# A change to a kernel

A Trainium2 kernel in Tile. Each change is traced through the code before it is run; then its result is given, and at the end why.

## The inputs

From the reference program:

~~~python
D_MODEL = 1024
BATCH = 1
SEQ = 512
DEPTH = 2
HEAD_DIM = 64
N_HEADS = D_MODEL // HEAD_DIM
SB_HEADS = N_HEADS // 2
NSA_HEADS = N_HEADS - SB_HEADS
NSA_KV_GROUPS = 2
FOX_HEADS = N_HEADS
CMP_LEN = 32
CMP_STRIDE = 16
SEL_LEN = 64
SEL_TOP = 16
WINDOW = 512
N_BRANCH = 3
Q_BLOCK = 128
ROPE_THETA = 500000.0
ROT_DIM = HEAD_DIM // 4
D_FF = 256 * ((8 * D_MODEL // 3 + 255) // 256)
CONV_WIDTH = 3
NORM_EPS = 1e-6
N_EVEN = (DEPTH + 1) // 2
N_ODD = DEPTH // 2
SB_W = SB_HEADS * HEAD_DIM
NSA_QW = NSA_HEADS * HEAD_DIM
NSA_KVW = NSA_KV_GROUPS * HEAD_DIM
EVEN_SPLITS = (SB_W, SB_W, SB_W, NSA_QW) + (NSA_KVW,) * 6 + (NSA_HEADS * N_BRANCH,)
EVEN_IN = sum(EVEN_SPLITS)
FOX_W = FOX_HEADS * HEAD_DIM
ODD_SPLITS = (FOX_W, FOX_W, FOX_W, FOX_HEADS)
ODD_IN = sum(ODD_SPLITS)
kernel_name = 'hybrid_stickbreak_nsa_fox_convffn'
_drawn_inputs = setup_inputs
def setup_inputs(seed: int = 0) -> dict:
    key = jax.random.key(seed)
    k = jax.random.split(key, 17)
    def nrm(kk, shape, scale):
        return jax.random.normal(kk, shape, jnp.float32) * scale
    d = D_MODEL
    lc = CMP_LEN * HEAD_DIM
    return {
        'x': nrm(k[0], (BATCH, SEQ, d), 1.0),
        'attn_norm': 1.0 + nrm(k[1], (DEPTH, d), 0.02),
        'ffn_norm': 1.0 + nrm(k[2], (DEPTH, d), 0.02),
        'ev_w_in': nrm(k[3], (N_EVEN, d, EVEN_IN), d ** -0.5),
        'ev_cmp_pos_k': nrm(k[4], (N_EVEN, CMP_LEN, HEAD_DIM), 0.2),
        'ev_cmp_pos_v': nrm(k[5], (N_EVEN, CMP_LEN, HEAD_DIM), 0.2),
        'ev_cmp_w_k': nrm(k[6], (N_EVEN, lc, HEAD_DIM), lc ** -0.5),
        'ev_cmp_w_v': nrm(k[7], (N_EVEN, lc, HEAD_DIM), lc ** -0.5),
        'ev_w_out': nrm(k[8], (N_EVEN, SB_W + NSA_QW, d), (SB_W + NSA_QW) ** -0.5),
        'od_w_in': nrm(k[9], (N_ODD, d, ODD_IN), d ** -0.5),
        'od_b_f': 2.0 + nrm(k[10], (N_ODD, FOX_HEADS), 0.5),
        'od_w_out': nrm(k[11], (N_ODD, FOX_W, d), FOX_W ** -0.5),
        'ffn_w_in': nrm(k[12], (DEPTH, d, 2 * D_FF), d ** -0.5),
        'ffn_conv_w': nrm(k[13], (DEPTH, CONV_WIDTH, D_FF), CONV_WIDTH ** -0.5),
        'ffn_conv_b': nrm(k[14], (DEPTH, D_FF), 0.02),
        'ffn_w_out': nrm(k[15], (DEPTH, D_FF, d), D_FF ** -0.5),
        'final_norm': 1.0 + nrm(k[16], (d,), 0.02),
    }
def setup_inputs(seed=0):
    import zlib
    import numpy as np
    out = dict(_drawn_inputs(seed))
    spreads = {}
    factors = {'attn_norm': 3.165,
     'ffn_norm': 2.782,
     'ev_cmp_pos_k': 8.0,
     'ffn_conv_b': 4.187,
     'final_norm': 2.864}
    for name, (base, spread) in spreads.items():
        noise = np.random.default_rng([zlib.crc32(name.encode()), seed]).standard_normal(out[name].shape)
        drawn = base * np.exp(spread * noise) if base else spread * noise
        out[name] = jnp.asarray(drawn.astype(out[name].dtype))
    for name, factor in factors.items():
        out[name] = (out[name] * factor).astype(out[name].dtype)
    return out
~~~

## The kernel

This version passes the check below. Parts that the changes do not touch are left out, as marked.

~~~python
# ... lines 1 to 3 stand in the diff
import concourse.tile as tile
from concourse import mybir
from concourse._compat import with_exitstack
F32 = mybir.dt.float32
F32R = mybir.dt.float32r
BF = mybir.dt.bfloat16
AF = mybir.ActivationFunctionType
ALU = mybir.AluOpType
AX = mybir.AxisListType
PSUM = bass.MemoryType.PSUM
P = 128
SEQ = 512
# ... lines 16 to 18 left out
NB = SEQ // P
NEG = -1.0e30
# ... lines 21 to 27 stand in the diff
        self.q = []
    def add(self, *gens):
        self.q.extend([g, False] for g in gens)
# ... lines 31 to 47 left out
    def get(self, d, key):
        while key not in d:
            self.step(1)
        return d[key]
class Ordered:
    def __init__(self, tc, engine, on, dma=False):
        self.tc, self.engine, self.on, self.dma = tc, engine, on, dma
# ... lines 55 to 67 left out
        self.prio, self.take, self.give, self.lat = prio, take, give, lat
        self.end = None
class Plan:
    LAG = 0.08
    def __init__(self, begin, wait, **bufs):
        self.bufs = {n: [0.0] * b for n, b in bufs.items()}
        self.free = dict(begin)
        self.wait = wait
        self.jobs = []
    def add(self, eng, cost, fn, *deps, prio=5.0, take=(), give=(), lat=0.0):
        j = Job(eng, cost, fn, [d for d in deps if d is not None], prio, take, give, lat)
        self.jobs.append(j)
        return j
    def _when(self, j):
        t = self.free[j.eng]
        for d in j.deps:
            if d.end is None:
                return None
            if d.eng != j.eng:
# ... lines 87 to 96 stand in the diff
            best = None
            ready = {}
            for j in self.jobs:
                t = self._when(j)
                if t is not None:
                    ready.setdefault(j.eng, []).append((t, j))
            assert ready, "the plan is stuck"
            for r in ready.values():
                t0 = min(t for t, _ in r)
                t, j = min((x for x in r if x[0] <= t0 + self.wait.get(x[1].eng, 0.03)), key=lambda x: x[1].prio)
# ... lines 107 to 118 left out
def trunk(ctx, tc, A):
    nc = tc.nc
    inorder = [False]
    pe, act, dve, pool, sp = [Ordered(tc, e, inorder, e is nc.sync)
# ... lines 123 to 125 left out
    xp = EP(tc.tile_pool(name="xp", bufs=1))
    wp = EP(tc.tile_pool(name="wp", bufs=2))
# ... lines 128 to 133 stand in the diff
        return s_banks()[:, 0]
    def table(last=None):
        if last is None:
# ... lines 137 to 162 left out
    def load_consts(pool0):
        maskb.append(pool0.tile([P, 2, 2, P], BF, name="maskb"))
# ... lines 165 to 170 left out
        ps = pp.tile([P, SEQ], F32, tag="t", bufs=1, name="t")
# ... lines 172 to 176 left out
    def weights(src, shape, alloc=None, pieces=1):
        w = wp.tile(shape, F32, tag="wraw", bufs=2, name="wraw")
        h, l = alloc(shape) if alloc is not None else weight_parts(shape)
# ... lines 180 to 186 left out
        dve.tensor_sub(l, w, h.bitcast(F32))
        return h, l
# ... lines 189 to 195 stand in the diff
            mm(ps, h[:, k], XL[k], False, k == NK - 1)
            if k == NK - 1:
                use(ps)
            yield
    def vgroup(srcs, n, use, allocs=(None, None)):
        ws = [weights(s, [P, NK // 2, n], a) for s, a in zip(srcs, allocs)]
# ... lines 202 to 208 stand in the diff
                mm(o, XH[k][:, t], h[:, k % 4], k == 0, False)
                mm(o, XH[k][:, t], l[:, k % 4], False, False)
# ... lines 211 to 240 left out
        act.activation(u, ss, AF.Ln, bias=eps, scale=1.0 / D)
        act.activation(r, u, AF.Exp, scale=-0.5)
# ... lines 243 to 245 left out
    def finish(fp, src, oh, ol):
# ... lines 247 to 272 left out
        def scale(b, cs):
# ... lines 274 to 285 left out
        sqs = {}
        added = []
# ... lines 288 to 294 stand in the diff
                sqs[m, b] = square(m, b, ps)
                if b and m == ms[0]:
                    norm(0)
                elif b and m < ms[3]:
                    with tc.issue_after(added[-1]):
                        scale(0, {ms[1]: range(0, 3), ms[2]: range(3, 5)}[m])
        with tc.issue_after(added[-1]):
            norm(1)
            scale(0, range(5, NK))
            scale(1, range(NK))
    def norm_stats(tok):
        st = s_banks()
        ps, ps2 = st[:, 0], st[:, 1]
# ... lines 308 to 313 left out
    def evac(qp, ps, scale, tag, bufs):
# ... lines 315 to 317 left out
        else:
            dve.scalar_tensor_tensor(f, ps, scale, rstd, op0=ALU.mult, op1=ALU.mult)
        return f
    def put_v(vt, h0, nh, tb, ps, c0):
        src = ps[:, c0:c0 + nh * 64].rearrange("p (h d) -> p h d", d=64)
        act.activation(vt[:, h0:h0 + nh, tb], src, AF.Copy, scale=rtok[:, tb:tb + 1])
    HALF = (slice(0, 64), slice(64, 128))
    SM = [None]
    class Mixer:
# ... lines 327 to 332 stand in the diff
            def load():
                box["w"] = wp.tile(shape, F32, tag="wraw", bufs=2, name="wraw")
                w = box["w"] if split is None else box["w"].rearrange("p (m k) c -> p m k c", k=split)
# ... lines 336 to 339 left out
            a = self.plan.add("SP", 0.35, load, self.prev_load, prio=p, take=("wraw",), lat=3.3)
            b = self.plan.add("ACT", 0.19 + 0.00085 * n, hi, a, prio=p, take=(token,))
            c = self.plan.add("DVE", 0.16 + 0.00104 * n, lambda: dve.tensor_sub(box["l"], box["w"], box["h"].bitcast(F32)),
                              b, prio=p, give=("wraw",))
            self.prev_load = a
            return box, c
        def dense(self, w, k0, n, mv, after=(), end=True):
            box, j = {}, None
# ... lines 348 to 354 stand in the diff
                    mm(box["ps"], h, xl, False, k == n - 1)
                j = self.plan.add("PE", 0.69, step, w[1], j, *(after if k == 0 else ()), prio=100 + self.seq,
# ... lines 357 to 360 left out
        def evac(self, bj, scale, tag, bufs, token=None):
            b, j = bj
            box = {}
            def fn():
                box["f"] = evac(self.qp, b["ps"], scale, tag, bufs)
            return box, self.plan.add("DVE", 0.69, fn, j, prio=1, give=("mm",), take=(token,) if token else ())
        def values(self, srcs, n, places, out, more=None):
            ws = [self.weights(a, [P, NK // 2, n], *p) for a, p in zip(srcs, places)]
            last, j = None, None
            for tb in range(NB):
                t = slice(tb * P, tb * P + P)
                box = {}
# ... lines 373 to 379 stand in the diff
                            mm(o, XH[c][:, t], h[:, c % 4], c == 0, False)
                            mm(o, XH[c][:, t], l[:, c % 4], False, False)
                            mm(o, XL[c][:, t], h[:, c % 4], False, c == NK - 1)
                    end = tb == NB - 1
                    j = self.plan.add("PE", 0.73, step, ws[0][1], ws[1][1], j, prio=100 + self.seq, take=("mm",) if k == 0 else (),
                                      give=(places[k // 4][1],) if end and k % 4 == 2 else ())
                last = self.plan.add("ACT", 0.48, lambda tb=tb, box=box: put_v(out(tb), 0, 4, tb, box["ps"], 0), j, last,
                                     prio=1, give=() if more else ("mm",), take=("vt",) if tb == 0 and "vt" in self.plan.bufs else ())
                if more:
                    last = more(tb, box, last)
            return last
        def project(self, A_wo, ms, a, n, OH, OL, after, use=None):
# ... lines 392 to 396 left out
                j = self.plan.add("DVE", 0.69, lambda m=m, b=b: dve.tensor_add(X[m], X[m], b["ps"]), j, prio=1, give=("mm",))
                if use is not None:
                    use(m, j)
        def feed(self, m, layer, j):
# ... lines 401 to 407 left out
            def add():
                if m == 0:
                    pool.tensor_copy(ACC[0], box["sq"])
                else:
                    pool.tensor_add(ACC[0], ACC[0], box["sq"])
            def scaled():
                XH[m] = xp.tile([P, SEQ], F32R, tag=f"xh{m}", name=f"xh{m}")
                XL[m] = xp.tile([P, SEQ], F32R, tag=f"xl{m}", name=f"xl{m}")
                act.activation(XH[m], X[m], AF.Copy, scale=g)
            a = self.plan.add("ACT", 0.73, scaled, j, prio=4)
            self.plan.add("DVE", 0.75, lambda: dve.scalar_tensor_tensor(XL[m], X[m], g, XH[m].bitcast(F32), op0=ALU.mult, op1=ALU.subtract),
                          a, prio=4)
            a = self.plan.add("ACT", 0.62, square, j, prio=4.5, take=("sq",))
            self.plan.add("POOL", 1.35, add, a, prio=4, give=("sq",))
        def pair(self, n, q, k, vt, vh, done=None, sb=False, bias=None, gate=None, gj=None, cmp=None, o=None, first=True, last=True,
                 give=()):
            plan, B = self.plan, {}
# ... lines 425 to 451 stand in the diff
                        return B["lt", ii][:, :, 0:w2]
                    def ev(ii=ii, off=off, w2=w2):
                        return B["e"][:, :, off:off + w2]
                    def a1(ii=ii, w2=w2, lv=lv):
                        B["lt", ii] = self.ap.tile([P, 2, SEQ], F32, tag="lt", bufs=2, name="lt")
                        act.activation(lv(), B["s", ii][:, :, 0:w2], AF.Abs)
                    c = 0.2 + 0.00083 * 2 * w2
                    d = 0.15 + 0.00104 * 2 * w2
                    j = plan.add("ACT", c, a1, j, prio=2 + u, take=("lt",))
                    j = plan.add("ACT", c, lambda lv=lv: act.activation(lv(), lv(), AF.Exp, scale=-1.0), j, prio=2 + u)
                    j = plan.add("ACT", c, lambda lv=lv: act.activation(lv(), lv(), AF.Ln, bias=1.0), j, prio=2 + u)
                    j = plan.add("DVE", d, lambda lv=lv, ii=ii, w2=w2: dve.scalar_tensor_tensor(
                        lv(), B["s", ii][:, :, 0:w2], 0.0, lv(), op0=ALU.max, op1=ALU.add), j, prio=2 + u)
                    for i in ii:
                        for hd in range(2):
                            def scan(i=i, hd=hd, off=off, lv=lv, ev=ev):
                                c = EOFF[i] - off
                                ei, li = ev()[:, hd, c:c + P * (i + 1)], lv()[:, hd, c:c + P * (i + 1)]
                                dve.tensor_tensor_scan(ei[:, ::-1], li[:, ::-1], li[:, ::-1], 0.0, op0=ALU.add, op1=ALU.bypass)
                            fin = (i, hd) == (ii[-1], 1)
                            j = plan.add("DVE", 0.15 + 0.00206 * P * (i + 1), scan, j, prio=2 + u, give=("lt",) if fin else ())
                    j = plan.add("DVE", d, lambda ii=ii, w2=w2, ev=ev: dve.tensor_sub(ev(), B["s", ii][:, :, 0:w2], ev()), j,
                                 prio=2 + u, give=("s",))
                    j = plan.add("ACT", c, lambda ev=ev: act.activation(ev(), ev(), AF.Exp), j, prio=2 + u)
                    for i in ii:
                        for hd in range(2):
                            ex[i, hd] = j
                    continue
                es = {}
                for i in reversed(ii):
                    w, c = P * (i + 1), EOFF[i] - off
                    for hd in range(2):
# ... lines 484 to 490 stand in the diff
                            act.activation(ei, ei, AF.Exp, bias=B["nm"][:, hd, i:i + 1], scale=-1.0, accum_out=B["dn"][:, hd, i:i + 1])
# ... lines 492 to 518 stand in the diff
                    if g == 0:
                        B["ph"] = self.ap.tile([P, 2560], F32, tag="ph", bufs=2, name="ph")
                    ps = B["t", g] = pp.tile([P, SEQ], F32, tag="t", bufs=1, name="t")
                    for hd, jb in TGRP[g]:
                        for i in range(jb, NB):
                            c = POFF[hd][jb] - 512 * g + (i - jb) * P
                            pe.transpose(ps[:, c:c + P], B["e"][:, hd, EOFF[i] + jb * P:EOFF[i] + jb * P + P], ident)
                need = [ex[i, hd] for hd, jb in TGRP[g] for i in range(jb, NB)]
                j = plan.add("PE", 0.42, T, *need, tj[0] if tj else None, prio=20 + u + 0.001 * g,
# ... lines 528 to 533 stand in the diff
                need = need + [self.cmp_transpose(cmp, cs, u)]
            def V():
                if o is None or "o" not in o:
                    B["o"] = pp.tile([P, SEQ], F32, tag="o", bufs=1, name="o")
                    if o is not None:
                        o["o"] = B["o"]
                        for b in range(2):
                            mm(B["o"], cmp["vz"]["vz"][:, b], cmp["pc"], b == 0, False)
                else:
                    B["o"] = o["o"]
                v = vt[0]()
                for jb in (0, 1, 3, 2):
                    w = SEQ - jb * P
                    for hd, r in enumerate(HALF):
                        p0 = POFF[hd][jb]
                        mm(B["o"][r, jb * P:SEQ], v[:, vh + hd, jb], B["ph"][:, p0:p0 + w], first and jb == 0, last and jb == 2)
            j = plan.add("PE", 2.4 + (0.64 if cmp else 0), V, vt[1], self.prev_v, *need, *([cmp["vz"]["job"]] if cmp else ()), prio=10 + u,
                         take=("o",) if first or cmp else (), give=("ph", "pc") if cmp else ("ph",))
            self.prev_v = j
            if done is None:
                return j
            ob = {}
            def oh():
                ob["h"], ob["l"] = done()
# ... lines 558 to 568 stand in the diff
            def d1():
                c["s"] = SM[0].tile(shape, F32, tag="cs", bufs=1, name="cs")
                c["m"] = SM[0].tile([P, NB, 2], F32, tag="cmx", bufs=1, name="cmx")
                z = c["ps"][:, 0:256].rearrange("p (t h c) -> p t h c", h=2, c=32)
                dve.tensor_tensor(c["s"], z, c["cm"].unsqueeze(2).to_broadcast(shape), op=ALU.add)
            def d2():
                dve.tensor_reduce(c["m"], c["s"], axis=AX.X, op=ALU.max)
                dve.tensor_tensor(c["s"], c["s"], c["m"].unsqueeze(3).to_broadcast(shape), op=ALU.subtract)
            def d3():
                m = c["m"]
                dve.tensor_reduce(m, c["s"], axis=AX.X, op=ALU.add)
                dve.reciprocal(m, m)
# ... lines 581 to 588 stand in the diff
        def cmp_transpose(self, c, ready, u):
            plan = self.plan
            def T():
                c["pt"] = pp.tile([P, SEQ], F32, tag="t", bufs=1, name="t")
                for i in range(NB):
# ... lines 594 to 597 left out
            j = plan.add("PE", 0.45, T, ready, prio=21 + u, take=("t", "pc"), give=("cs",))
            j = plan.add("ACT", 0.6, hi, j, prio=1)
            return plan.add("DVE", 0.7, lambda: dve.tensor_sub(c["pc"][64:128], c["pt"][0:64], c["pc"][0:64].bitcast(F32)), j,
                            prio=1, give=("t",))
    def proj(m, srcs, o, use=None):
        ws = [(weights(src, [P, kn, P]), kn) for src, kn in srcs]
# ... lines 604 to 610 stand in the diff
                mm(ps, h[:, kk], oh[k], k == 0, False)
                mm(ps, l[:, kk], oh[k], False, False)
                mm(ps, h[:, kk], ol[k], False, k == n - 1)
                k += 1
                if k == n:
                    dve.tensor_add(X[m], X[m], ps)
                    if use is not None:
                        use(m)
                yield
    def layer0():
        with ExitStack() as es:
# ... lines 622 to 624 left out
            sm = SM[0] = es.enter_context(tc.tile_pool(name="sm0", bufs=1))
            rc = c0.tile([P, SEQ], F32, tag="rc", name="rc")
            rs = c0.tile([P, SEQ], F32, tag="rs", name="rs")
            OH = [c0.tile([P, SEQ], F32R, name=f"oh{c}") for c in range(4)]
            OL = [c0.tile([P, SEQ], F32R, name=f"ol{c}") for c in range(4)]
# ... lines 630 to 637 left out
            gate = sm.tile([P, 3, 8, NB], F32, name="gate")
# ... lines 639 to 729 left out
            def rope(fj, give=()):
# ... lines 731 to 738 left out
                def turn():
# ... lines 740 to 742 left out
                return f, plan.add("DVE", 0.7, lambda: dve.tensor_add(f["f"], f["f"], b["s"]), t, prio=1, give=("swp", *give))
            def values(key, g, n, places=((v_own, "vw"), (None, "w")), more=None):
                tag = "vn" if key == "n" else "vt" + "AB"[key]
                def out(tb):
                    if tb == 0:
                        VT[key] = ap.tile([P, 4, NB, 64], F32, tag=tag, bufs=1, name="vt")
                    return VT[key]
                a = A[f"wv0_{g}"]
                return M.values([a[0], a[1]], n, places, out, more)
# ... lines 752 to 759 left out
            def blocks(key):
# ... lines 761 to 769 left out
                w2 = plan.add("SP", 0.35, lambda: sp.dma_start(b["wc"], A["wc" + key]), w, prio=2, lat=3.5)
# ... lines 771 to 778 left out
                        def add(g=g, half=half):
                            v = b["t2"][:, g, half * 16:half * 16 + 496]
                            v = v.rearrange("p (c r two) -> p r c two", r=8, two=2)[:, :, :, 0]
                            pb = b["pt"][:, half * 8:half * 8 + 8].unsqueeze(2).to_broadcast([P, 8, 31])
                            dve.tensor_add(b["gt"][:, half * 8:half * 8 + 8, g], v, pb)
                        j = plan.add("DVE", 0.58, add, *ds, j, prio=1.8)
                return b, plan.add("DVE", 0.0, lambda: None, j, w2, prio=1)
            def compressed_keys():
# ... lines 787 to 793 stand in the diff
                    r["kc"] = sm.tile([64, 2, 31], F32, name="kc")
                    r["kf"] = r["kc"].rearrange("p g c -> p (g c)")
                    dve.tensor_copy(r["kf"], r["ps"][0:64, 0:62])
                def zeros():
                    r["ks"] = sm.tile([64, 62], F32, name="ks")
                    pool.memset(r["ks"], 0.0)
                    r["bd"] = sm.tile([P, 2, 32], F32, name="bd")
                    pool.memset(r["bd"], 0.0)
# ... lines 802 to 804 left out
                def turn():
# ... lines 806 to 810 left out
                j = plan.add("PE", 3.2, products, j, prio=40, take=("mm",), give=("xa", "xb"))
                j = plan.add("DVE", 0.21, take, j, prio=1, give=("mm",))
                ds = [plan.add("SP", 0.35, lambda a=a, c=c: sp.dma_start(r["ks"][a:a + 8], r["kf"][c:c + 8]), j, z, prio=0, lat=1.6)
                      for a, c in ((0, 8), (8, 0))]
                j = plan.add("DVE", 0.63, turn, *ds, tb, prio=1)
                ds = [plan.add("SP", 0.35, lambda g=g: sp.dma_start(r["bd"][g * 64:g * 64 + 64, g, 0:31], r["kc"][:, g]), j, prio=0, lat=2.0)
                      for g in range(2)]
                r["job"] = plan.add("SP", 0.0, lambda: None, *ds, prio=0)
                return r
            def compressed_values():
# ... lines 821 to 827 stand in the diff
                    r["vc"] = sm.tile([64, 2, 64], F32R, name="vc")
                    act.copy(r["vc"][0:62, 0], r["ps"][0:62, 0:64])
# ... lines 830 to 832 left out
                z = plan.add("POOL", 0.3, zeros, prio=3)
                j = pj = plan.add("PE", 2.0, products, j, prio=40, take=("mm",), give=("xa", "xb"))
                j = plan.add("ACT", 0.21, hi, j, prio=1)
                j = plan.add("DVE", 0.21, lambda: dve.tensor_sub(r["vc"][0:62, 1], r["ps"][0:62, 0:64], r["vc"][0:62, 0].bitcast(F32)), j,
                             prio=1, give=("mm",))
# ... lines 838 to 858 left out
            gj = plan.add("DVE", 1.25, make_gates, vn, prio=1)
# ... lines 860 to 865 left out
            order = [("q", 2), ("q", 3), ("p", 0), ("p", 2), ("p", 4)]
            for p in range(4):
                oj[p] = M.pair(p, *SB[p], (lambda p=p: VT[p // 2], v1 if p > 1 else v0), 2 * (p % 2), lambda p=p: o_tiles(p),
                               sb=True, give=("q", "k"))
# ... lines 870 to 875 left out
            for p in range(4):
                c = dict(p=p, bd=ck, vz=cvz, cm=cm, cv=cv, gate=gate, gj=gj)
                o = {}
                for b, key in ((1, ks), (2, kw)):
                    oj[4 + p] = M.pair(4 + 2 * p + b - 1, nq[p], key, (lambda: VT["n"], vn), 2 * (b - 1), (lambda p=p: o_tiles(4 + p)) if b == 2 else None,
                                       gate=gate[:, b, 2 * p:2 * p + 2], gj=gj, cmp=c if b == 1 else None, o=o, first=False, last=b == 2,
# ... lines 882 to 894 left out
    def ffn(layer, nl, final):
        H = NK // 2
        W = SEQ // 2
        LO, HI = slice(0, W), slice(W, SEQ)
        with ExitStack() as es:
            fp = es.enter_context(tc.tile_pool(name=f"fp{layer}", bufs=2))
# ... lines 901 to 907 left out
            B = {n: [fp.tile([P, H, w], F32R, tag=f"{n}{x}", bufs=1, name=f"{n}{x}") for x in "hl"]
# ... lines 909 to 915 left out
                return add("DVE", 0.16 + 0.00104 * n, lambda: dve.tensor_sub(l(), x(), h().bitcast(F32)), j, prio=prio, give=give)
            def gate(c, box, *deps):
# ... lines 918 to 931 left out
                j = add("DVE", 0.69, lambda: dve.tensor_mul(box["b"], box["b"], box["t"]), *deps, prio=p, give=("tt",))
# ... lines 933 to 936 left out
                GJ[c] = add("DVE", 0.69, lambda: dve.tensor_sub(GL[c], box["b"], GH[c].bitcast(F32)), j, prio=p, give=("b",))
# ... lines 938 to 953 left out
                j = add("DVE", 0.69, lambda: dve.tensor_mul(ps["u"], r, r), j, prio=0)
                j = add("DVE", 0.75, lambda: dve.scalar_tensor_tensor(ps["u"], ps["t"], -0.5, ps["u"], op0=ALU.mult, op1=ALU.mult), j, prio=0)
                yield add("DVE", 0.75, lambda: dve.scalar_tensor_tensor(r, ps["u"], 1.5, r, op0=ALU.add, op1=ALU.mult), j, prio=0,
                          give=("sq", "sq"))
            nj = norm()
            next(nj)
            def plain(c, root):
                box = {}
                ps = []
                for u in range(2):
                    w = M.weights(A["wfi"][layer, 2 * c + u], [P, NK, P]) if c else (dict(h=first[u][0], l=first[u][1]), None)
                    lastu = (c, u) == (PLAIN - 1, 1)
                    bx, j = {}, None
# ... lines 967 to 973 stand in the diff
                            mm(bx["ps"], h, XL[k], False, k == NK - 1)
                        give = (("w",) if k == NK - 1 else ()) + (("slot",) if lastu else ())
                        j = add("PE", 0.685, step, w[1], j, prio=100 + c, take=("mm",) if k == 0 else (), give=give)
                        if (c, u, k) == (0, 0, NK - 2):
                            root.append(next(nj))
                    ps.append((bx, j))
# ... lines 980 to 996 left out
                        x["d1"], x["d3"] = g_tile("gl", F32), g_tile("gl", F32)
# ... lines 998 to 1001 left out
                s1 = add(e, cost, lambda: eng.tensor_sub(x["d1"][:, LO], x[k][:, LO], x[k][:, HI]), j, prio=p)
                s2 = add(e, cost, lambda: eng.tensor_add(x["d1"][:, HI], x[k + H][:, HI], x["d1"][:, LO]), s1, prio=p)
# ... lines 1004 to 1011 left out
            order = [None] * 3
            count = [0]
            def seven(c):
                w, box, sm, sj = [None] * 4, {}, {}, {}
                n0 = c * 0.001
                def load(u, pool_, tag):
# ... lines 1018 to 1038 left out
                    pj[n] = add("DVE", 0.69, lambda: dve.tensor_sub(parts[n][1], x(), parts[n][0].bitcast(F32)), j, prio=1.2 + n0, give=give)
# ... lines 1040 to 1084 left out
                v = take("DVE", 0.42, lambda: dve.tensor_sub(bv(HI), bv(LO), box[2]), j, u, give=("s",))
                j = product(3, "p4", "b22", "o")
                c12 = take("DVE", 0.42, lambda: dve.tensor_sub(av(HI), box[3], bv(HI)), j, v, give=("o",))
# ... lines 1088 to 1090 left out
                c11 = take("DVE", 0.42, lambda: dve.tensor_add(av(LO), av(LO), box[5]), j, u, give=("t",))
                t = gate(c, box, c11, c12)
                j = product(6, "b2", "t4", "s")
                c21 = take("DVE", 0.42, lambda: dve.tensor_sub(bv(LO), bv(LO), box[6]), j, c22, give=("s",))
                gated(c, box, t, c21)
            fo = [None]
            def out(m, p, use=None):
                c0, c1 = PARTS[p]
                n = c1 - c0
                w, bx = {}, {}
                q = 1.3 + 0.01 * p + 0.001 * m
                def load():
# ... lines 1103 to 1107 left out
                j = M.prev_load = add("SP", 0.35, load, M.prev_load, prio=q, take=("wo",), lat=2.8)
                j = add("ACT", 0.19 + 0.00085 * n * P, hi, j, prio=q, take=("w",))
                wj = add("DVE", 0.16 + 0.00104 * n * P, lambda: dve.tensor_sub(w["l"], w["w"], w["h"].bitcast(F32)), j, prio=q, give=("wo",))
                j = fo[0]
# ... lines 1112 to 1118 stand in the diff
                        mm(bx["ps"], h, gl, False, k == n - 1)
                    give = (("w",) if k == n - 1 else ()) + (("g",) * n if (k, m) == (n - 1, NK - 1) else ())
                    j = add("PE", 0.685, step, wj, j, GJ[c0 + k], prio=200 + p, take=("mm",) if k == 0 else (), give=give)
                fo[0] = j
                j = add("DVE", 0.69, lambda: dve.tensor_add(X[m], X[m], bx["ps"]), j, prio=1, give=("mm",))
                if use is not None:
                    use(m, j)
            def sevens(cs):
                for c in cs:
# ... lines 1128 to 1171 left out
    def layer1():
        with ExitStack() as es:
            qp = es.enter_context(tc.tile_pool(name="qp1", bufs=2))
            ap = es.enter_context(tc.tile_pool(name="ap1", bufs=2))
            c1 = es.enter_context(tc.tile_pool(name="c1", bufs=1))
            sm = SM[0] = es.enter_context(tc.tile_pool(name="sm1", bufs=1))
            OH = [c1.tile([P, SEQ], F32R, name=f"oh{c}") for c in range(NK - 1)]
            OL = [c1.tile([P, SEQ], F32R, name=f"ol{c}") for c in range(NK - 1)]
            def o_tiles(c):
                if c == NK - 1:
                    OH.append(c1.tile([P, SEQ], F32R, tag="lf", name="oh7"))
                    OL.append(c1.tile([P, SEQ], F32R, tag="uo", name="ol7"))
# ... lines 1184 to 1222 left out
            def cums():
                ps = s_bank()
                for tb in range(NB):
                    mm(ps[0:16, tb * P:SEQ], lf[:, tb], uo[:, 0:SEQ - tb * P], tb == 0, tb == NB - 1)
                cs = wp.tile([16, SEQ], F32, tag="sq", bufs=2, name="csum")
                act.activation(cs, ps[0:16], AF.Copy, scale=-1.0)
                sp.dma_start(cd, cs)
            plan = Plan(dict(PE=0.0, ACT=-1.0, DVE=0.0, POOL=-5.0, SP=-5.0), dict(PE=0.03), wraw=2, w=2, vw=1, mm=2, s=2, t=1, o=1, e=2, ph=2, q=3, k=3, cb=2, vt=2, sq=2)
            M = Mixer(plan, qp, ap)
# ... lines 1232 to 1249 stand in the diff
                   unit(U[1], q_use(1)), unit(U[9], k_use(1)))
            fl.step(NK - 1)
            norm_stats(True)
            fl.get(VT, 0)
# ... lines 1254 to 1256 left out
            def values(g):
                def out(tb):
                    if tb == 0:
                        VT[g] = ap.tile([P, 4, NB, 64], F32, tag="vt", bufs=2, name="vt")
                    return VT[g]
                return M.values(wv(g), 256, ((v_l1, "vw"), (None, "w")), out)
# ... lines 1263 to 1297 left out
def _consts():
    f = np.float32
    inv = (f(500000.0) ** (-(np.arange(8, dtype=f) * f(2.0) / f(16)))).astype(f)
    def rope(pos):
        ang = (pos.astype(f)[:, None] * inv[None, :]).astype(f)
        c, s = np.cos(ang).astype(f), np.sin(ang).astype(f)
        C = np.ones((64, len(pos)), f)
        S = np.zeros((64, len(pos)), f)
# ... lines 1306 to 1308 left out
    C, S = rope(np.arange(SEQ))
# ... lines 1310 to 1360 left out
def kernel(**inputs):
# ... lines 1362 to 1365 left out
    A = {n: nc.dram_tensor(n, a.shape, mybir.dt.from_np(a.dtype), kind="ExternalInput").ap() for n, a in arrays.items()}
    A["out"] = nc.dram_tensor("out", (NK, P, SEQ), F32, kind="ExternalOutput").ap()
# ... lines 1368 to 1371 left out
~~~

## The check

Each version is built for the chip and then run in the instruction-level simulator with its race detector on. The run must end, and the outputs must be finite and agree with the reference within bounds. A version can fail by a data race, a semaphore race, a deadlock, NaN or inf, wrong values, a read of memory that it has not written, or a refusal by the build. The simulator fills memory that was never written with NaN and refuses most reads of bytes that still belong to an earlier tile. Tile gives a tile its slot at its first write; tiles of one tag take their slots in the order in which the code first writes them, while other ready work may be reordered; a deadlock over slots is found when the kernel is built.

## Change 1, to the kernel above

~~~diff
--- before.py
+++ after.py
@@ -1,3 +1,4 @@
+from collections import deque
 from contextlib import ExitStack
 import numpy as np
 import concourse.bass as bass
@@ -21,7 +22,9 @@
 EPS = 1e-6
 POFF = ({0: 0, 1: 512, 3: 896, 2: 1024}, {2: 1280, 0: 1536, 1: 2048, 3: 2432})
 TGRP = (((0, 0),), ((0, 1), (0, 3)), ((0, 2), (1, 2)), ((1, 0),), ((1, 1), (1, 3)))
-EOFF = [0, 128, 384, 768]
+EOFF = [256, 0, 384, 768]
+SBGRP = ((3,), (0, 2), (1,))
+SMGRP = ((1,), (3,), (0, 2))
 NPERM = [0, 4, 1, 5, 2, 6, 3, 7]
 class Fill:
     def __init__(self):
@@ -87,10 +90,11 @@
                 t = max(t, d.end + (0.25 if d.eng == "PE" else self.LAG))
             elif d.lat:
                 t = max(t, d.end + self.LAG)
-        for n in j.take:
-            if not self.bufs[n]:
+        for n in set(j.take):
+            b = sorted(self.bufs[n])[:j.take.count(n)]
+            if len(b) < j.take.count(n):
                 return None
-            t = max(t, min(self.bufs[n]) + self.LAG)
+            t = max(t, b[-1] + self.LAG)
         return t
     def run(self):
         while self.jobs:
@@ -128,6 +132,12 @@
     pp = EP(tc.tile_pool(name="pp", bufs=2, space=PSUM))
     def mm(out, l, r, st, sp_):
         pe.matmul(out, l, r, start=st, stop=sp_)
+    banks = deque(("mm0", "mm1"))
+    def mm_bank(turn=True):
+        tag = banks[0]
+        if turn:
+            banks.rotate(1)
+        return pp.tile([P, SEQ], F32, tag=tag, bufs=1, name="mm")
     def s_banks():
         return pp.tile([P, 2, SEQ], F32, tag="s", bufs=2, name="s")
     def s_bank():
@@ -189,7 +199,7 @@
     def unit(src, use, ps=None, hl=None):
         h, l = weights(src, [P, NK, P]) if hl is None else hl
         yield
-        ps = pp.tile([P, SEQ], F32, tag="mm", bufs=2, name="mm") if ps is None else ps()
+        ps = mm_bank() if ps is None else ps()
         for k in range(NK):
             mm(ps, h[:, k], XH[k], k == 0, False)
             mm(ps, l[:, k], XH[k], False, False)
@@ -202,7 +212,7 @@
         yield
         for tb in range(NB):
             t = slice(tb * P, tb * P + P)
-            ps = pp.tile([P, SEQ], F32, tag="mm", bufs=2, name="mm")
+            ps = mm_bank()
             for k in range(NK):
                 h, l = ws[k // 4]
                 o = ps[:, 0:n]
@@ -288,7 +298,7 @@
         for b in range(2):
             for m in ms:
                 tag = ("mm", "mm", "t", "o")[m - ms[0]]
-                ps = pp.tile([P, SEQ], F32, tag=tag, bufs=2 if tag == "mm" else 1, name=tag)
+                ps = mm_bank() if tag == "mm" else pp.tile([P, SEQ], F32, tag=tag, bufs=1, name=tag)
                 products(m, b, ps, range(n))
                 if m == ms[3]:
                     mm(st[:, b, 0:width[b]], ones, ACC[0][:, parts[b]], True, False)
@@ -327,6 +337,7 @@
         def __init__(self, plan, qp, ap):
             self.plan, self.qp, self.ap = plan, qp, ap
             self.seq, self.prev_load, self.prev_v = 0, None, None
+            self.copied = [None, None]
         def weights(self, src, shape, place=None, token="w", split=None):
             box, n, self.seq = {}, shape[1] * shape[2], self.seq + 1
             p = 1.2 + 0.001 * self.seq
@@ -348,7 +359,7 @@
             for k in range(n):
                 def step(k=k):
                     if k == 0:
-                        box["ps"] = pp.tile([P, SEQ], F32, tag="mm", bufs=2, name="mm")
+                        box["ps"] = mm_bank()
                     h, l, (xh, xl) = w[0]["h"][:, k0 + k], w[0]["l"][:, k0 + k], mv(k)
                     mm(box["ps"], h, xh, k == 0, False)
                     mm(box["ps"], l, xh, False, False)
@@ -373,7 +384,7 @@
                 for k in range(0, NK, 2):
                     def step(k=k, t=t, box=box):
                         if k == 0:
-                            box["ps"] = pp.tile([P, SEQ], F32, tag="mm", bufs=2, name="mm")
+                            box["ps"] = mm_bank()
                         o = box["ps"][:, 0:n]
                         for c in (k, k + 1):
                             h, l = ws[c // 4][0]["h"], ws[c // 4][0]["l"]
@@ -425,27 +436,35 @@
             u = 0.01 * n
             ex = {}
             sj = []
-            for ii in ((3,), (2,), (0, 1)):
+            groups = SBGRP if sb else SMGRP
+            for ii in groups:
                 w2 = sum(P * (i + 1) for i in ii)
                 off = EOFF[ii[0]]
                 def S(ii=ii, off=off):
-                    if ii == (3,):
+                    if ii == groups[0]:
                         B["e"] = self.ap.tile([P, 2, 1280], F32, tag="e", bufs=2, name="e")
                         if not sb:
                             B["nm"] = SM[0].tile([P, 2, NB], F32, tag="nm", bufs=2, name="nm")
                             B["dn"] = SM[0].tile([P, 2, NB], F32, tag="dn", bufs=2, name="dn")
-                    ps = B["s", ii] = s_banks()
+                    if sb or ii != (1,):
+                        B["s", ii] = s_banks()
+                        ps = [B["s", ii][:, hd] for hd in range(2)]
+                    else:
+                        ps = pp.tile([P, SEQ], F32, tag="t", bufs=1, name="t"), mm_bank(False)
+                    B["z", ii] = ps
                     for i in ii:
                         w, c, t = P * (i + 1), EOFF[i] - off, slice(i * P, i * P + P)
                         for hd, r in enumerate(HALF):
-                            mm(ps[:, hd, c:c + w], q[0]["f"][r, t], k[0]["f"][r, 0:w], True, not sb)
+                            mm(ps[hd][:, c:c + w], q[0]["f"][r, t], k[0]["f"][r, 0:w], True, not sb)
                         if sb:
                             for hd, r in enumerate(HALF):
-                                z = ps[:, hd, c:c + w]
+                                z = ps[hd][:, c:c + w]
                                 for d in range(2):
                                     mm(z[:, i * P:i * P + P], maskb[0][r, 0, d], maskb[0][r, 1, d], False, d == 1)
-                j = plan.add("PE", 0.1 + 0.00167 * w2 + (0.1 if sb else 0), S, q[1], k[1], sj[-1] if sj else None, prio=30 + u + 0.001 * len(sj),
-                             take=("s", "e") if ii == (3,) else ("s",), give=give if ii == (0, 1) else ())
+                take = {0: ("s", "s", "e"), 1: (), 2: ("s",)}[len(sj)] if sb else () if sj else ("t", "mm", "s", "s", "e")
+                free = ("s",) if sb or ii != (1,) else ("t", "mm")
+                j = plan.add("PE", 0.1 + 0.00167 * w2 + (0.1 if sb else 0), S, q[1], k[1], sj[-1] if sj else self.copied[-2],
+                             prio=30 + u if sb and ii == (1,) else 0 if sj else 5 + u, take=take, give=give if ii == groups[-1] else ())
                 sj.append(j)
                 if sb:
                     def lv(ii=ii, w2=w2):
@@ -484,7 +503,7 @@
                         def ttr(i=i, hd=hd, w=w, c=c, ii=ii):
                             ei = B["e"][:, hd, EOFF[i]:EOFF[i] + w]
                             add = mk[:, 384 - P * i:512] if bias is None else bias[0]["cb"][:, hd, EOFF[i]:EOFF[i] + w]
-                            dve.tensor_tensor_reduce(ei, B["s", ii][:, hd, c:c + w], add, scale=-1.0, scalar=3.0e38,
+                            dve.tensor_tensor_reduce(ei, B["z", ii][hd][:, c:c + w], add, scale=-1.0, scalar=3.0e38,
                                                      op0=ALU.add, op1=ALU.min, accum_out=B["nm"][:, hd, i:i + 1])
                         def ex_(i=i, hd=hd, w=w):
                             ei = B["e"][:, hd, EOFF[i]:EOFF[i] + w]
@@ -492,27 +511,25 @@
                         fin = (i, hd) == (ii[0], 1)
                         j = plan.add("DVE", 0.24 + 0.00104 * w, ttr, sj[-1], j if (i, hd) != (ii[-1], 0) else None,
                                      bias[1][ii] if bias else None, prio=2 + u,
-                                     give=(("s", "cb") if bias and ii == (0, 1) else ("s",)) if fin else ())
+                                     give=((*free, "cb") if bias and ii == (0, 2) else free) if fin else ())
                         es[i, hd] = plan.add("ACT", 0.25 + 0.0009 * w, ex_, j, prio=2 + u)
                 ex.update(es)
-                if ii == (3,):
+                if ii != (0, 2):
                     continue
-                b = ii[0]
-                def rec(b=b):
-                    dn = B["dn"][:, :, b:b + 2]
+                def rec():
+                    dn = B["dn"]
                     dve.reciprocal(dn, dn)
                     if gate is not None:
-                        dve.tensor_mul(dn, dn, gate[:, :, b:b + 2])
-                j = plan.add("DVE", 0.4 if gate is not None else 0.22, rec, gj, *[ex[i, hd] for i in (b, b + 1) for hd in range(2)], prio=1.5 + u)
-                for i in (b + 1, b):
+                        dve.tensor_mul(dn, dn, gate)
+                j = plan.add("DVE", 0.4 if gate is not None else 0.22, rec, gj, *ex.values(), prio=1.5 + u)
+                for i in (0, 1, 2, 3):
                     for hd in range(2):
                         def sc(i=i, hd=hd):
                             ei = B["e"][:, hd, EOFF[i]:EOFF[i] + P * (i + 1)]
                             pool.tensor_scalar(ei, ei, B["dn"][:, hd, i:i + 1], 1.0, op0=ALU.mult, op1=ALU.mult)
                         ex[i, hd] = plan.add("POOL", 0.28 + 0.0008 * P * (i + 1), sc, j, prio=2 + u)
-            self.last_s = sj[-1]
             if cmp:
-                cs = self.cmp_scores(cmp, q, u)
+                cs = self.cmp_scores(cmp, q, u, sj[-1])
             tj = []
             for g in range(5):
                 def T(g=g):
@@ -528,6 +545,7 @@
                              take=("t", "ph") if g == 0 else ("t",), give=())
                 tj.append(j)
                 tj.append(plan.add("ACT", 0.6, lambda g=g: act.copy(B["ph"][:, 512 * g:512 * g + 512], B["t", g]), j, prio=1, give=("t",)))
+            self.copied.append(tj[-1])
             free_e = plan.add("SP", 0.0, lambda: None, *tj[0::2], prio=0, give=("e",))
             need = tj[1::2]
             if cmp:
@@ -558,11 +576,11 @@
                 act.copy(ob["h"], B["o"])
             a = plan.add("ACT", 0.6, oh, j, prio=1)
             return plan.add("DVE", 0.7, lambda: dve.tensor_sub(ob["l"], B["o"], ob["h"].bitcast(F32)), a, prio=1, give=("o",))
-        def cmp_scores(self, c, q, u):
+        def cmp_scores(self, c, q, u, sj):
             plan, p = self.plan, c["p"]
             shape = [P, NB, 2, 32]
             def S():
-                c["ps"] = s_bank()
+                c["ps"] = mm_bank(False)
                 bd = c["bd"]["bd"].rearrange("p h c -> p (h c)")
                 for i in range(NB):
                     mm(c["ps"][:, i * 64:i * 64 + 64], q[0]["f"][:, i * P:i * P + P], bd, True, True)
@@ -581,8 +599,8 @@
                 dve.tensor_mul(m, m, c["cv"].unsqueeze(2).to_broadcast([P, NB, 2]))
                 dve.tensor_mul(m, m, c["gate"][:, 0, 2 * p:2 * p + 2].rearrange("p h t -> p t h"))
                 dve.tensor_tensor(c["s"], c["s"], m.unsqueeze(3).to_broadcast(shape), op=ALU.mult)
-            j = plan.add("PE", 1.0, S, q[1], c["bd"]["job"], prio=31 + u, take=("s", "cs"))
-            j = plan.add("DVE", 0.42, d1, j, prio=2 + u, give=("s",))
+            j = plan.add("PE", 1.0, S, q[1], c["bd"]["job"], sj, prio=0.5, take=("mm", "cs"))
+            j = plan.add("DVE", 0.42, d1, j, prio=1, give=("mm",))
             j = plan.add("DVE", 0.85, d2, j, prio=2 + u)
             j = plan.add("ACT", 0.42, lambda: act.activation(c["s"], c["s"], AF.Exp), j, prio=2 + u)
             return plan.add("DVE", 1.5, d3, j, c["gj"], prio=2 + u)
@@ -604,7 +622,7 @@
         n = sum(kn for _, kn in srcs)
         yield
         oh, ol = o()
-        ps = pp.tile([P, SEQ], F32, tag="mm", bufs=2, name="mm")
+        ps = mm_bank()
         k = 0
         for (h, l), kn in ws:
             for kk in range(kn):
@@ -787,7 +805,7 @@
                 b, j = blocks("k")
                 r = {}
                 def products():
-                    r["ps"] = pp.tile([P, SEQ], F32, tag="mm", bufs=2, name="mm")
+                    r["ps"] = mm_bank()
                     for lp in range(16):
                         mm(r["ps"][0:64, 0:62], b["wc"][:, lp], b["gt"][:, lp].rearrange("p g c -> p (g c)"), lp == 0, lp == 15)
                 def take():
@@ -821,7 +839,7 @@
                 b, j = blocks("v")
                 r = {}
                 def products():
-                    r["ps"] = pp.tile([P, SEQ], F32, tag="mm", bufs=2, name="mm")
+                    r["ps"] = mm_bank()
                     for lp in range(16):
                         mm(r["ps"][0:62, 0:64], b["gt"][:, lp].rearrange("p g c -> p (g c)"), b["wc"][:, lp], lp == 0, lp == 15)
                 def hi():
@@ -967,7 +985,7 @@
                     for k in range(NK):
                         def step(k=k, w=w, bx=bx):
                             if k == 0:
-                                bx["ps"] = pp.tile([P, SEQ], F32, tag="mm", bufs=2, name="mm")
+                                bx["ps"] = mm_bank()
                             h, l = w[0]["h"][:, k], w[0]["l"][:, k]
                             mm(bx["ps"], h, XH[k], k == 0, False)
                             mm(bx["ps"], l, XH[k], False, False)
@@ -1112,7 +1130,7 @@
                 for k in range(n):
                     def step(k=k):
                         if k == 0:
-                            bx["ps"] = pp.tile([P, SEQ], F32, tag="mm", bufs=2, name="mm")
+                            bx["ps"] = mm_bank()
                         h, l, gh, gl = w["h"][:, k], w["l"][:, k], GH[c0 + k], GL[c0 + k]
                         mm(bx["ps"], h, gh, k == 0, False)
                         mm(bx["ps"], l, gh, False, False)
@@ -1232,18 +1250,19 @@
             def gates(p):
                 b, js = {}, {}
                 j = None
-                for i in reversed(range(NB)):
+                order = (1, 3, 2, 0)
+                for n, i in enumerate(order):
                     w = P * (i + 1)
                     def load(i=i, w=w):
-                        if i == NB - 1:
+                        if i == order[0]:
                             b["cb"] = ap.tile([P, 2, 1280], F32, tag="cb", bufs=2, name="cb")
                         sp.dma_start(b["cb"][:, :, EOFF[i]:EOFF[i] + w], cd[2 * p:2 * p + 2, 0:w].unsqueeze(0).to_broadcast([P, 2, w]))
                     def mask(i=i, w=w):
                         d = b["cb"][:, :, EOFF[i] + w - P:EOFF[i] + w]
                         pool.tensor_tensor(d, d, mk[:, 384:512].unsqueeze(1).to_broadcast([P, 2, P]), op=ALU.add)
-                    j = plan.add("SP", 0.35, load, j, prio=2 + 0.01 * p, take=("cb",) if i == NB - 1 else (), lat=4.0)
-                    js[i] = plan.add("POOL", 0.75, mask, j, js.get(i + 1), prio=3)
-                return b, {(3,): js[3], (2,): js[2], (0, 1): js[0]}
+                    j = plan.add("SP", 0.35, load, j, prio=2 + 0.01 * p, take=("cb",) if n == 0 else (), lat=4.0)
+                    js[i] = plan.add("POOL", 0.75, mask, j, js[order[n - 1]] if n else None, prio=3)
+                return b, {(1,): js[1], (3,): js[3], (0, 2): js[0]}
             fl = Fill()
             v_l1 = lambda sh: tuple(ap.tile([P, NK // 2, 272], F32R, tag=t, bufs=1, name=t)[:, :, 0:sh[2]] for t in ("vhi", "vlo"))
             fl.add(unit(U[0], q_use(0), s_bank), vgroup(wv(0), 272, v_use(0), (v_l1, None)), unit(U[8], k_use(0)),
~~~

### Trace

1. Hunks in diff order.
 - `deque` import.
 - `EOFF` becomes [256, 0, 384, 768]; `SBGRP` and `SMGRP` name the query-block groups.
 - `Plan._when` counts repeated tokens in `take`.
 - `mm_bank` replaces PSUM tag "mm" (bufs=2) by tags "mm0" and "mm1" (bufs=1 each), alternating; `turn=False` uses the head tag without rotating. `unit`, `vgroup`, the function using `st`, `dense`, `values`, `proj`, both `products`, `plain` and `out` use it.
 - `Mixer.copied` is added.
 - `pair`: softmax group (1,) goes to a "t" bank and an mm bank; new takes, gives and priorities; one `rec` for all four blocks; `last_s` is dropped.
 - `cmp_scores` moves from "s" to an mm bank and depends on the last score job.
 - layer 1 `gates` loads in order 1, 3, 2, 0.

2. Do the new offsets tile the 1280 columns? Widths are 128, 256, 384, 512. Block 1 covers 0..256, block 0 256..384, block 2 384..768, block 3 768..1280. Group (0, 2) has off = 256 and w2 = 512, so c = 0 for block 0 and 128 for block 2, ending at 512. Group (1,) has c = 0 and w = 256; group (3,) has c = 0 and w = 512. `ev` reads `off:off + w2`, contiguous in each case. The transposes read `EOFF[i] + jb * P`, at most EOFF[i] + w. No overlap and no hole.

3. Two blocks share a bank in group (0, 2): can one start flag damage the other? In the stick-breaking form block 0 runs its start matmul and then its masks before block 2's start matmul. The Trainium skill's PSUM page says a start clears written bits over the bank and quadrants but not data. Block 0's sum is finished by then and its columns are disjoint from 128..512, so its data stays.

4. Row tiles: heads use rows 0:64 and 64:128, and two row tiles of one tiling mode must not write one bank and quadrant together. Head 0 of group (1,) goes to "t" and head 1 to the mm bank, through `ps[hd][:, c:c + w]`. The other groups use the two banks of `s_banks()`. Different banks each time, and each mask uses the same `r` as its head.

5. PSUM space: "s" 2 x 2 banks, mm0 1, mm1 1, "t" 1, "o" 1, a total of 8 banks, exactly the capacity. Every printed `tag="mm"` allocation is replaced, including the one chosen by `tag == "mm"`. The bodies of `product` and other helpers are left out.

6. Tokens, softmax pair: the first job takes t, mm, s, s, e; later ones take nothing. Gives: `free` is ("t", "mm") at the last read of group (1,), and ("s",) at (3,) and at (0, 2), so two s return. `fin` is `(ii[0], 1)`; reversed((0, 2)) visits 2 and then 0, so fin is (0, 1), the last. "cb" is given there. Stick-breaking: s, s, e, then nothing, then s; three gives of "s". Balanced. `_when` sorts and requires enough entries, so a double take is timed by the second entry; the removal code in `run` is left out, though its loop over `take` is not altered by the diff.

7. `rec` now runs once, when ii == (0, 2), the last of `SMGRP`. `ex.update(es)` precedes it, so `ex.values()` holds all eight exponentials, and every element of `dn` [P, 2, 4] has an accumulator write before the reciprocal. `gate[:, b, 2p:2p+2]` is [P, 2, NB], the same shape. Normalising runs on SBUF operands on the GpSimd queue, legal as before. `T` depends on `ex[i, hd]`, overwritten by the scaling jobs.

8. `gates`: n = 0 loads block 1 and allocates `cb`; then 3, 2, 0. `js[order[n - 1]]` gives None, js[1], js[3], js[2]. The returned keys match `SMGRP`, and js[0] follows js[2], covering group (0, 2). Each mask adds on the last 128 columns of its block. Written before read.

9. `copied` starts with two None: pair 0 and pair 1 see None, pair 2 sees pair 0's last copy. Pairs are created in sequence, so no dependency points forward. With e = 2 this keeps the "e" slots in order. Whether an omitted line still reads `last_s` is not visible.

10. Does the unrotated bank collide with itself? A compressed pair's S(1,) takes, say, mm0 without turning, and `cmp_scores` then takes mm0 again. If the plan sees a second mm token free, it may place the compressed scores on the PE right after the three score jobs, while the real slot waits for the add-and-min of group (1,) on VectorE. That wait has a cycle only if `d1` (priority 1) precedes that VectorE op in order. Times from T: S(1,) ends at 0.53, S(3,) at 1.48, S(0, 2) at 2.44, compressed scores at 3.44, so `d1` is ready at 3.69. The group (1,) ops are ready at 0.78 and take about 0.51 each, done by about 1.8. The s tokens make S(1,) start after the preceding softmax pair's reads. Nearly 2.4 us of more urgent VectorE work would have to land in that gap. Possible on paper, with no printed line forcing it. With a dense chain holding the other bank, the plan waits for the right token anyway.

11. Can alternation bind a new chain to the wrong bank? Chain D on mm1, S(1,) on mm0, then chain E gets mm0, since the head did not turn; after that the head is mm1, D's bank. The order matches as long as D's evacuation comes before E's. An evacuation waiting for a "q" or "k" token, while a later chain releases, would break it: the next user would wait on D's bank, and D on a score job behind it in PE order. The tokens are q = 3 and k = 3 in layer 1, and score jobs now have priority 5 + u or 0 against 100 for dense steps. In layer 1 a q and k chain pair costs about 11 us of PE, against about 10 us of VectorE or ScalarE work for a pair, so the dense work does not run three pairs ahead. The same count answers whether both mm tokens can be held by blocked evacuations while a first score job needs one. In layer 0 the lines that issue the order are left out.

12. The function with `st`: for each b, two `mm_bank()` calls, then "t", then "o". Two turns per b, so each bank is reused after two allocations, and the read by `square` precedes reuse in emission order. Nothing there depends on a later PE instruction.

13. Weighing: indices, tokens, start flags, banks and the merged reciprocal all close. Slots still order every reuse, so no race comes from reuse. The riskiest new access is the mm bank taken without a turn, used by S(1,) and again by the compressed scores; what closes it is the plan's early VectorE reads, with `free` returning "t" and "mm" before `d1` is ready. The residual fault, if any, would be a slot deadlock at build. The forecast is a pass.

Verdict before the run: it passes the check (chance of passing: 66 in 100).

### Result

The version passed the check.

## Why change 1 passed

A near version failed with a data race:

~~~text
PsumBankConflict: PSUM bank conflict (core 0): PE WRITE(t_409) and the earlier PE WRITE(t_409) both use PSUM bank 0, partitions 0-31, and nothing orders them: the earlier instruction is PE instruction #156 and engine PE is only synchronized with PE instructions through #125. PSUM collision: two Tensor Engine matmuls from different row tiles (stationary operands at SBUF partitions 0 and 64, tiling mode 64x128) write the same PSUM bank quadrant (partitions 0-127 and 0-127) without ordering. The PE array runs different row tiles of one tiling mode concurrently; on trn2 this is NRT error 1004 (PSUM_COLLISION) at 4 or more fp32 columns per matmul and silently wrong sums at 1-2 columns.
[cut]
~~~

From that version to this one (the hunks that bear on the fault; 18 others are left out):

~~~diff
--- before.py
+++ after.py
@@ -130,4 +133,10 @@
     def mm(out, l, r, st, sp_):
         pe.matmul(out, l, r, start=st, stop=sp_)
+    banks = deque(("mm0", "mm1"))
+    def mm_bank(turn=True):
+        tag = banks[0]
+        if turn:
+            banks.rotate(1)
+        return pp.tile([P, SEQ], F32, tag=tag, bufs=1, name="mm")
     def s_banks():
         return pp.tile([P, 2, SEQ], F32, tag="s", bufs=2, name="s")
@@ -428,30 +437,33 @@
             ex = {}
             sj = []
-            for ii in EGRP:
+            groups = SBGRP if sb else SMGRP
+            for ii in groups:
                 w2 = sum(P * (i + 1) for i in ii)
                 off = EOFF[ii[0]]
-                bank = "t" if ii == (1,) else "s"
                 def S(ii=ii, off=off):
-                    if ii == (3,):
+                    if ii == groups[0]:
                         B["e"] = self.ap.tile([P, 2, 1280], F32, tag="e", bufs=2, name="e")
                         if not sb:
                             B["nm"] = SM[0].tile([P, 2, NB], F32, tag="nm", bufs=2, name="nm")
                             B["dn"] = SM[0].tile([P, 2, NB], F32, tag="dn", bufs=2, name="dn")
-                    if ii == (1,):
-                        ps = pp.tile([P, SEQ], F32, tag="t", bufs=1, name="t").rearrange("p (h c) -> p h c", h=2)
+                    if sb or ii != (1,):
+                        B["s", ii] = s_banks()
+                        ps = [B["s", ii][:, hd] for hd in range(2)]
                     else:
-                        ps = s_banks()
-                    B["s", ii] = ps
+                        ps = pp.tile([P, SEQ], F32, tag="t", bufs=1, name="t"), mm_bank(False)
+                    B["z", ii] = ps
                     for i in ii:
                         w, c, t = P * (i + 1), EOFF[i] - off, slice(i * P, i * P + P)
                         for hd, r in enumerate(HALF):
-                            mm(ps[:, hd, c:c + w], q[0]["f"][r, t], k[0]["f"][r, 0:w], True, not sb)
+                            mm(ps[hd][:, c:c + w], q[0]["f"][r, t], k[0]["f"][r, 0:w], True, not sb)
                         if sb:
                             for hd, r in enumerate(HALF):
-                                z = ps[:, hd, c:c + w]
+                                z = ps[hd][:, c:c + w]
                                 for d in range(2):
                                     mm(z[:, i * P:i * P + P], maskb[0][r, 0, d], maskb[0][r, 1, d], False, d == 1)
+                take = {0: ("s", "s", "e"), 1: (), 2: ("s",)}[len(sj)] if sb else () if sj else ("t", "mm", "s", "s", "e")
+                free = ("s",) if sb or ii != (1,) else ("t", "mm")
                 j = plan.add("PE", 0.1 + 0.00167 * w2 + (0.1 if sb else 0), S, q[1], k[1], sj[-1] if sj else self.copied[-2],
-                             prio=0 if sj else 5 + u, take=() if sj else ("s", "s", "t", "e"), give=give if ii == EGRP[-1] else ())
+                             prio=30 + u if sb and ii == (1,) else 0 if sj else 5 + u, take=take, give=give if ii == groups[-1] else ())
                 sj.append(j)
                 if sb:
@@ -492,5 +504,5 @@
                             ei = B["e"][:, hd, EOFF[i]:EOFF[i] + w]
                             add = mk[:, 384 - P * i:512] if bias is None else bias[0]["cb"][:, hd, EOFF[i]:EOFF[i] + w]
-                            dve.tensor_tensor_reduce(ei, B["s", ii][:, hd, c:c + w], add, scale=-1.0, scalar=3.0e38,
+                            dve.tensor_tensor_reduce(ei, B["z", ii][hd][:, c:c + w], add, scale=-1.0, scalar=3.0e38,
                                                      op0=ALU.add, op1=ALU.min, accum_out=B["nm"][:, hd, i:i + 1])
                         def ex_(i=i, hd=hd, w=w):
~~~

The easiest place to break was softmax group `(1,)`. It has two heads of 256 fp32 columns, which together fill exactly one 2 KiB bank. The heads are multiplied from `HALF` rows 0:64 and 64:128, so they are different row tiles issued back to back. The passing line gives each head its own bank: `ps = pp.tile([P, SEQ], F32, tag="t", bufs=1, name="t"), mm_bank(False)`. The reader follows it through `B["z", ii][hd]`.

The near version packed both heads into one "t" tile with `.rearrange("p (h c) -> p h c", h=2)`, and its `if ii == (1,):` had no test of `sb`, so it did so in stick-breaking pairs as well as softmax ones. Its message names PE writes to `t_409` from stationary partitions 0 and 64, tiling mode 64x128, in PSUM bank 0. The earlier write is PE instruction #156, and PE is synchronized only through #125. The part of the message shown names no source lines and not which kind of pair; the row partitions make matmuls of the two heads in `S` (scores, or the masks of a stick-breaking pair) the likely pair, since the transposes in `T` have no such 64-row split.

The rule is in the message and on the Trainium skill's PSUM page: row tiles of one tiling mode may not write one bank and quadrant without ordering.

All other groups, including stick-breaking `(1,)`, use `s_banks()`, shape `[P, 2, SEQ]`, where each head has its own 2 KiB bank. Group `(0, 2)` shares a bank only between blocks of one head, hence one row tile.

On a chip. No chip run of this version is shown, and a pass in the simulator leaves that open.

The trace in hindsight. The forecast was right. Step 4 decided it: it named the two row tiles and found their banks different.

Step 11 is false where it says "score jobs now have priority 5 + u or 0": the stick-breaking `(1,)` job has `30 + u`. Step 10 is too strong where it says that with a dense chain on the other bank "the plan waits for the right token anyway": the "mm" tokens name no bank, so one given back by that chain's evacuation would let `cmp_scores` be placed too. The other recounts hold: 8 banks, eight exponentials, and 3.69 for `d1`.

Steps 10 and 11 left a slot deadlock open as a matter of timing, resting on estimated costs; the passing build settles that none occurs in this schedule. Step 12 rested on `square`, and step 6 on the removal code in `run`, both left out. Step 9's doubt about a leftover `last_s` reader is settled only for lines that ran.

To carry over. When score tiles are repacked into fewer PSUM banks, check for each bank which stationary row halves write it: heads at partitions 0 and 64, in one tiling mode and writing the same quadrant, need separate banks unless their matmuls are ordered, even when their columns are disjoint.
